# A change to a kernel

A Trainium2 kernel in raw Bass. Each change is traced through the code before it is run; then its result is given, and at the end why.

## The inputs

From the reference program:

~~~python
D_MODEL = 2048
BATCH = 1
SEQ = 256
DEPTH = 1
CTX_LEN = 256
GRID_W = 64
HEAD_DIM = 128
ATT_W = (3 * D_MODEL) // 4
N_Q_HEADS = ATT_W // HEAD_DIM
N_KV_HEADS = 4
Q_PER_KV = N_Q_HEADS // N_KV_HEADS
KV_W = N_KV_HEADS * HEAD_DIM
FNET_W = D_MODEL // 4
N_FNET_GROUPS = 4
FNET_GROUP = FNET_W // N_FNET_GROUPS
ROPE_THETA = 10000.0
ROPE_AXIS_DIM = HEAD_DIM // 2
ROPE_NFREQ = ROPE_AXIS_DIM // 2
Q_BLOCK = 128
EPS = 1e-6
OFF_Q = 0
OFF_K = OFF_Q + ATT_W
OFF_V = OFF_K + KV_W
OFF_ZA = OFF_V + KV_W
OFF_UB = OFF_ZA + ATT_W
OFF_ZB = OFF_UB + FNET_W
OFF_GA = OFF_ZB + FNET_W
OFF_GB = OFF_GA + D_MODEL
IN_W = OFF_GB + D_MODEL
R_ZA = 0
R_UB = OFF_UB - OFF_ZA
R_ZB = OFF_ZB - OFF_ZA
R_GA = OFF_GA - OFF_ZA
R_GB = OFF_GB - OFF_ZA
DEPTH_2 = 2
N_MIXERS = 2
N_SSD_LAYERS = (DEPTH_2 + 1) // 2
N_DSA_LAYERS = DEPTH_2 // 2
DN_ALPHA = (2.0 * DEPTH_2) ** 0.25
DN_BETA = (8.0 * DEPTH_2) ** -0.25
LN_EPS = 1e-5
RMS_EPS = 1e-6
SSD_EXPAND = 2
SSD_D_INNER = SSD_EXPAND * D_MODEL
def setup_inputs(seed=0):
    out = dict(first_inputs(seed))
    for name, value in second_inputs(seed + 1).items():
        if name != "x":
            out[name + "_2"] = value
    return out
def setup_inputs(seed=0):
    import zlib
    import numpy as np
    out = dict(_drawn_inputs(seed))
    spreads = {}
    factors = {'ctx': 3.193,
     'b_ada': 7.295,
     'norm_g': 8.0,
     'q_norm_g': 8.0,
     'k_norm_g': 8.0,
     'final_g': 4.876,
     'ssd_conv_b_2': 5.303,
     'ssd_d_skip_2': 25.742,
     'ssd_norm_g_2': 7.802,
     'dsa_q_norm_g_2': 8.0,
     'dsa_kv_norm_g_2': 8.0}
    for name, (base, spread) in spreads.items():
        noise = np.random.default_rng([zlib.crc32(name.encode()), seed]).standard_normal(out[name].shape)
        drawn = base * np.exp(spread * noise) if base else spread * noise
        out[name] = __import__('jax').numpy.asarray(drawn.astype(out[name].dtype))
    for name, factor in factors.items():
        out[name] = (out[name] * factor).astype(out[name].dtype)
    return out
~~~

## The kernel

This version passes the check below. Parts that the changes do not touch are left out, as marked.

~~~python
from contextlib import ExitStack
import numpy as np
import concourse.bass as bass
from concourse import mybir
F32 = mybir.dt.float32
F32R = mybir.dt.float32r
ALU = mybir.AluOpType
ACT = mybir.ActivationFunctionType
AX_X = mybir.AxisListType.X
ds = bass.ds
P = 128
L = 256
TT = L // P
D = 2048
KD = D // P
CB = 512
# ... lines 17 to 20 left out
ATT_SCALE = DH ** -0.5
COL_Q, COL_K, COL_V, COL_ZA, COL_UB, COL_ZB, COL_GA, COL_GB = 0, 1536, 2048, 2560, 4096, 4608, 5120, 7168
G, R, HD, NS = 8, 8, 64, 128
SSD_IN = 10304
ALPHA = 4.0 ** 0.25
# ... lines 26 to 30 left out
T_ID = 0
T_TRI = T_ID + 128
# ... lines 33 to 39 left out
T_W = T_DFTC + 256
T_TX = T_ROPE
# ... lines 42 to 49 left out
V_W = 374
RAW = 4
SPLIT = 4
HI2 = 4096
# ... lines 54 to 59 stand in the diff
    t[:, T_ID:T_ID + 128] = np.eye(P)
    tri = (i[:, None] <= i[None, :]).astype(np.float32)
    t[:, T_TRI:T_TRI + 384] = np.concatenate([tri, np.ones((P, P)), tri], 1)
    t[:, T_NEG:T_NEG + 128] = np.where(i[None, :] > i[:, None], NEG, 0.0)
# ... lines 64 to 72 left out
        for tt in range(TT):
# ... lines 74 to 90 left out
def tile_list():
    tiles = []
    def blocks(seg, n, per, dmas=1, width=CB):
        for b in range(n):
            for j in range(per):
                tiles.append((seg, b, j, dmas, width))
    blocks("ada", 8, 4)
    blocks("in", 10, 4)
    blocks("gate_a", 4, 4)
    blocks("gate_b", 4, 8)
    blocks("proj", 4, 4)
# ... lines 102 to 109 stand in the diff
    blocks("idx_q", 2, 1)
    blocks("lat_gate", 6, 4)
    for b in range(8):
        tiles.append(("head_q", b, 0, 1, CB))
        tiles.append(("head_kv", b, 0, 4, CB))
    blocks("lat_out", 4, 8)
    return tiles
def build(nc, a, out, acs_dram):
    TILES = tile_list()
    NU = 2 * len(TILES)
    FIRST = {}
# ... lines 121 to 124 left out
    def linear(f, n, step, i):
        if isinstance(i, int):
            return f(n + step * i)
        return f(n) + i * (f(n + step) - f(n))
    def width(unit):
# ... lines 130 to 136 stand in the diff
                    seg == "in" and b in (1, 5, 6, 7, 8, 9))
                BLOCKS.append((seg, "act" if scalar else "dve"))
# ... lines 139 to 144 stand in the diff
        n = BI[seg]
        if isinstance(b, int):
            return freed_count(BLOCKS[n + b][1], n + b)
        return freed_count(BLOCKS[n][1], n) + b
    def ready(seg, b=0):
        per = 2 * (1 + max(t[2] for t in TILES if t[0] == seg))
        return 2 * FIRST[seg] + per + per * b
    with ExitStack() as ctx:
# ... lines 153 to 158 left out
        raw = nc.alloc_sbuf_tensor_at("raw", [P, RAW, 4, CB], F32, offset=at)
# ... lines 160 to 165 left out
        actf = nc.alloc_sbuf_tensor_at("actf", [P, 2 * KD * L], F32, offset=at)
        at += 2 * KD * L * 4
        gated = nc.alloc_sbuf_tensor_at("gated", [P, 2, 32, L], F32R, offset=at)
        gatedf = nc.alloc_sbuf_tensor_at("gatedf", [P, 2 * 32 * L], F32, offset=at)
# ... lines 170 to 173 left out
        side = nc.alloc_sbuf_tensor_at("side", [P, 4096], F32, offset=at)
        at += 4096 * 4
        tables = nc.alloc_sbuf_tensor_at("tables", [P, T_W], F32, offset=at)
# ... lines 177 to 181 left out
        t1 = nc.alloc_sbuf_tensor_at("t1", [P, 256], F32, offset=at)
# ... lines 183 to 185 left out
        sm = nc.alloc_sbuf_tensor_at("sm", [P, 96], F32, offset=at)
        at += 96 * 4
        arena = ctx.enter_context(nc.sbuf_tensor("arena", [P, (at - nc.sbuf_base) // 4], F32))
        ident = tables[:, T_ID:T_ID + 128]
        tx = tables[:, T_TX:T_TX + 1792]
        ps = ctx.enter_context(nc.psum_tensor("ps", [P, 8, 512], F32))
        raw_landed = [sem(f"raw_landed{s}") for s in range(RAW)]
        hi_done = sem("hi_done")
        lo_done = sem("lo_done")
        units_used = sem("units_used")
        act_freed = sem("act_freed")
        dve_freed = sem("dve_freed")
        def tile_source(seg, b, j):
            def rows(w, k0, c0, n=CB, chunks=4):
                return w[k0:k0 + chunks * P, :].rearrange("(c p) n -> p c n", p=P)[:, :, ds(c0, n)]
            k0 = j * 512
# ... lines 202 to 217 left out
            if seg == "out":
                return [(0, 4, rows(a["w_out"], k0, b * CB))]
            if seg == "ssd_x":
                return [(0, 4, rows(a["ssd_w_in_2"], k0, b * CB + 4096))]
            if seg == "ssd_bc":
# ... lines 223 to 228 stand in the diff
                return [(0, 4, rows(a["dsa_w_in_2"], k0, 512, 336))]
            if seg == "idx_q":
                return [(0, 4, rows(a["dsa_w_idx_q_2"], 0, b * CB))]
            if seg == "lat_gate0":
# ... lines 233 to 244 left out
        def each(engine, turns, body):
            body(0)
            if turns > 1:
                with engine.Fori(1, turns) as i:
                    body(i)
# ... lines 250 to 271 left out
        S = {n: sem(n) for n in names}
        block = ctx.enter_context(nc.Block())
        @block.sync
        def _(sp):
            def load(n, b, i=0, step=0):
                seg, _, j, _, w = TILES[n]
                if n >= RAW or not isinstance(i, int):
                    sp.wait_ge(lo_done, 2 * (n - RAW) + 2 + 2 * step * i)
                for c0, c, src in tile_source(seg, b, j):
                    sp.dma_start(raw[:, n % RAW, c0:c0 + c, :w], src).then_inc(raw_landed[n % RAW], 16)
            def segment(seg, per, nblocks):
                n0 = FIRST[seg]
                def two(i):
                    for k in range(2):
                        for j in range(per):
                            load(n0 + k * per + j, 2 * i + k, i, 2 * per)
                each(sp, nblocks // 2, two)
            segment("ada", 4, 8)
            for n in range(FIRST["in"], FIRST["gate_a"]):
                load(n, TILES[n][1])
            segment("gate_a", 4, 4)
            segment("gate_b", 8, 4)
            segment("proj", 4, 4)
# ... lines 295 to 309 stand in the diff
            def heads(i):
                for k in range(2):
                    for j in range(2):
                        load(FIRST["head_q"] + 2 * k + j, 2 * i + k, i, 4)
# ... lines 314 to 316 left out
        def _(e):
            def split(u, i=0, step=0):
                t, h = u // 2, u % 2
                w = width(u)
                if h == 0:
                    e.wait_ge(raw_landed[t % RAW], linear(landed, t, step // 2, i))
                if u >= SPLIT:
                    e.wait_ge(units_used, linear(lambda v: v - SPLIT + 1, u, step, i))
                e.activation(w_hi[:, u % SPLIT, :, :w], raw[:, t % RAW, 2 * h:2 * h + 2, :w],
                             ACT.Copy).then_inc(hi_done, 1)
            def splits(u0, n, i=0, step=0):
                for u in range(u0, u0 + n):
                    if u < NU:
                        split(u, i, step)
            def fixed():
                e.wait_ge(S["small_loaded"], 16 * 13)
            def segment(seg, per, nblocks, epilogue):
                u0 = 2 * FIRST[seg]
                def two(i):
                    for k in range(2):
                        splits(u0 + (k * per * 2) + 4, 2 * per, i, 4 * per)
                        epilogue(2 * i + k, k)
                last_apart(e, seg, nblocks // 2, two)
# ... lines 340 to 408 left out
            for b in range(6):
# ... lines 410 to 412 left out
                if b in (0, 2, 3, 4):
                    for tt in range(4 if b == 0 else 2):
                        bank = tt if b == 0 else (0 if b % 2 == 0 else 2) + tt
# ... lines 416 to 437 left out
            def kv_turn(kv):
                def ahead(m):
                    if isinstance(kv, int):
                        split(u0 + 48 + 8 * kv + m)
                    else:
                        split(u0 + 48 + m, kv, 8)
                def exps(j):
                    e.wait_ge(S["max_ready"], 3 * kv + j + 1)
                    e.wait_ge(S["probs_turned"], 3 * kv + j)
                    for tt in range(2):
                        e.activation(probs[:, tt * 512:(tt + 1) * 512], ps[:, 4 + tt, :], ACT.Exp,
                                     bias=sm[:, 58 + tt:59 + tt], scale=ATT_SCALE,
# ... lines 450 to 453 left out
                def high(j):
# ... lines 455 to 532 left out
            def conv_silu(dst, nb, b):
                for n in range(2):
# ... lines 535 to 539 left out
                    e.activation(dst[:, n * 512:(n + 1) * 512], tx[:, n * 512:(n + 1) * 512],
                                 ACT.Silu).then_inc(S["conv_silu"], 1)
            def x_tokens(b, k):
                e.wait_ge(S["xt_turned"], b + 1)
                fixed()
                e.activation(gatedf[:, ds(1024 * b, 1024)].rearrange("p (b c) -> p b c", b=2),
                             ps[:, 4 + 2 * k:6 + 2 * k, :], ACT.Copy).then_inc(S["xt_copied"], 1)
# ... lines 547 to 556 left out
            def conv_bc(i):
                for k in range(2):
# ... lines 559 to 564 left out
                    conv_silu(side[:, ds(b * 1024, 1024)], 8, b)
            each(e, 2, conv_bc)
            def dt_splits(u0):
# ... lines 568 to 574 stand in the diff
                e.activation(tx[0:64, 512:768], tx[0:64, 256:512], ACT.Exp, scale=-1.0).then_inc(S["dt_act"], 1)
                splits(u0 + 1, 1)
# ... lines 577 to 604 stand in the diff
                    e.wait_ge(S["acs_staged"], g + 1)
                    e.wait_ge(S["y_mm"], g)
                for h in range(4 * n, 4 * n + 4):
                    for tt in range(2):
                        o = h * 384 + tt * 256
                        w = 256 - tt * 128
                        ins = e.activation(ex[:, o:o + w], rb[:, h * 256 + tt * 128:h * 256 + 256], ACT.Relu,
                                           scale=-1.0, bias=sm[:, 76 + tt * 8 + h:77 + tt * 8 + h])
                ins.then_inc(S["diff_ready"], 1)
# ... lines 614 to 654 stand in the diff
                e.wait_ge(rstd, 1)
                for q in range(4):
                    for n in range(2):
                        piece = x[:, n, q * 512:(q + 1) * 512]
                        e.activation(piece, piece, ACT.Identity, scale=sm[:, 44 + n:45 + n],
                                     bias=sm[:, 46 + n:47 + n]).then_inc(act_sem, 1)
# ... lines 661 to 664 left out
            e.wait_ge(units_used, ready("lat_q"))
            for n in range(2):
                e.activation(tx[:, n * 512:(n + 1) * 512], ps[:, n, :], ACT.Copy).then_inc(act_freed if n == 1 else S["half_read"], 1)
            splits(u0 + 12, 8)
            e.wait_ge(units_used, ready("lat_kv"))
            for n in range(2):
                e.activation(tx[:, 1024 + n * 336:1360 + n * 336], ps[:, 2 + n, 0:336], ACT.Copy).then_inc(act_freed if n == 1 else S["half_read"], 1)
            e.wait_ge(act_freed, freed("lat_kv"))
            lats = [tx[:, 0:512], tx[:, 512:1024], tx[:, 1024:1280], tx[:, 1360:1616]]
            for n, v in enumerate(lats):
                if n:
                    e.wait_ge(S["lat_sq"], n)
                e.activation(t0[:, 0:512 if n < 2 else 256], v, ACT.Square, accum_out=sm[:, 32 + n:33 + n]).then_inc(S["lat_sq"], 1)
            def gate_silu(seg, first):
                def go(b, k):
                    e.wait_ge(units_used, ready(seg, b))
# ... lines 681 to 715 left out
            def heads_turn(t, k, ahead, i, softmax=True, project=True):
# ... lines 717 to 730 left out
                def high(h):
# ... lines 732 to 775 left out
        def _(e):
            def split(u, i=0, step=0):
                t, h = u // 2, u % 2
                w = width(u)
                e.wait_ge(hi_done, linear(lambda v: v + 1, u, step, i))
                e.tensor_tensor(w_lo[:, u % SPLIT, :, :w], raw[:, t % RAW, 2 * h:2 * h + 2, :w],
                                w_hi[:, u % SPLIT, :, :w].bitcast(F32), ALU.subtract).then_inc(lo_done, 1)
            def splits(u0, n, i=0, step=0):
                for u in range(u0, u0 + n):
                    if u < NU:
                        split(u, i, step)
            def segment(seg, per, nblocks, epilogue):
                u0 = 2 * FIRST[seg]
                def two(i):
                    for k in range(2):
                        splits(u0 + (k * per * 2) + 4, 2 * per, i, 4 * per)
                        epilogue(2 * i + k, k)
                last_apart(e, seg, nblocks // 2, two)
# ... lines 794 to 909 left out
                def ahead(m):
                    if isinstance(kv, int):
                        split(u0 + 48 + 8 * kv + m)
                    else:
                        split(u0 + 48 + m, kv, 8)
# ... lines 915 to 1055 left out
            def dt_splits(u0):
                def step(ins):
                    ins.then_inc(S["dt_step"], 1)
                e.wait_ge(S["dt_act"], 1)
                step(e.scalar_tensor_tensor(out=mag, in0=y, scalar=-1.0, in1=y, op0=ALU.mult, op1=ALU.max))
                splits(u0, 1)
                e.wait_ge(S["dt_act"], 3)
# ... lines 1063 to 1071 left out
                e.wait_ge(S["dt_act"], 4)
# ... lines 1073 to 1077 left out
                splits(u0 + 3, 1)
                e.wait_ge(S["dt_step"], 8)
                step(e.tensor_scalar(adt, dt, sm[0:64, 66:67], -1.0, ALU.mult, ALU.mult))
                e.wait_ge(S["dt_step"], 9)
# ... lines 1082 to 1176 stand in the diff
                    for tt in range(2):
                        v = x[:, tt, ds(512 * b, 512)]
                        e.scalar_tensor_tensor(out=v, in0=v, scalar=ALPHA, in1=ps[:, 2 * k + tt, :], op0=ALU.mult,
                                               op1=ALU.add).then_inc(dve_freed if tt else S[name], 1)
                return go
            def layer_norm(dve, stats, act_sem, rstd, rows):
# ... lines 1183 to 1186 left out
                e.tensor_scalar(sm[:, 38:40], sm[:, 33:37:2], LN_EPS, None, ALU.add).then_inc(stats, 1)
# ... lines 1188 to 1192 left out
                e.wait_ge(rows, 32)
                for q in range(4):
# ... lines 1195 to 1198 left out
                    for n in range(2):
                        e.wait_ge(dve, 11 + 4 * q + n + 1)
                        v = x[:, n, q * 512:(q + 1) * 512]
                        e.tensor_tensor(v, v, side[:, D + q * 512:D + (q + 1) * 512], ALU.add).then_inc(dve, 1)
# ... lines 1203 to 1219 left out
            for c in range(6):
                bank, o = (4 + c // 2, (c % 2) * 256) if c < 4 else (6, (c - 4) * 256)
# ... lines 1222 to 1232 left out
            bias = side[:, 3456:3840]
# ... lines 1234 to 1338 left out
            add = residual("lat_out", "half_read")
# ... lines 1340 to 1345 left out
        def _(e):
            def fixed():
                e.wait_ge(S["small_loaded"], 16 * 13)
            def bc(dst, src, done):
                e.dma_start(dst, src.partition_broadcast(P)).then_inc(done, 16)
# ... lines 1351 to 1362 left out
            e.wait_ge(act_freed, freed("in", 1))
# ... lines 1364 to 1367 left out
            bc(side[:, D:2 * D], a["final_g"], S["final_loaded"])
            e.wait_ge(dve_freed, freed("out", 3))
            e.wait_ge(S["out_step"], 8)
            bc(t0[:, 384:448], a["ssd_d_skip_2"], S["rows_loaded"])
# ... lines 1372 to 1388 stand in the diff
                              t1[:, 0:128].rearrange("p (t h) -> p t h", t=2)[:, :, ds(8 * g, 8)]).then_inc(S["acs_staged"], 1)
                e.wait_ge(S["cb_ready"], g)
                fixed()
                e.tensor_copy(tx[:, 1024:1280], side[:, ds(256 * g, 256)]).then_inc(S["b_staged"], 1)
                e.wait_ge(S["y_lo"], 4 * g)
                fixed()
                e.tensor_copy(sm[:, 72:76], vec[:, ds(4 * g + V_SSDG, 4)]).then_inc(S["g_staged"], 1)
            each(e, G, stage_scan)
            e.wait_ge(S["cb_ready"], G)
# ... lines 1398 to 1400 left out
            e.wait_ge(units_used, 2 * FIRST["lat_out"])
# ... lines 1402 to 1409 left out
        def _(e):
            def unit(u, i, step, body):
                e.wait_ge(lo_done, linear(lambda v: v + 1, u, step, i))
                for c in range(2):
                    last = body(c, u % SPLIT)
                last.then_inc(units_used, 1)
            def tokens_out(banks, left, kc, slot, c, first, last, w=CB):
                for bank, (hi, lo) in zip(banks, left):
                    e.matmul(ps[:, bank, :w], hi, w_hi[:, slot, c, :w], start=first, stop=False)
                    e.matmul(ps[:, bank, :w], hi, w_lo[:, slot, c, :w], start=False, stop=False)
                    ins = e.matmul(ps[:, bank, :w], lo, w_hi[:, slot, c, :w], start=False, stop=last)
                return ins
# ... lines 1422 to 1430 left out
            def tok(src, kc, tt):
                return src[:, 0, kc, tt * P:(tt + 1) * P], src[:, 1, kc, tt * P:(tt + 1) * P]
            def gemm(u0, n, src, bank, by_token, i=0, step=0, w=CB, kc0=0, starts=True, ends=True, after=None):
                for m in range(n):
                    def body(c, slot, m=m):
                        kc = kc0 + 2 * m + c
                        if after is not None and kc % 4 == 0:
                            e.wait_ge(after, kc // 4 + 1)
                        first, last = starts and m == 0 and c == 0, ends and m == n - 1 and c == 1
                        if by_token:
                            return tokens_out((bank, bank + 1), (tok(src, kc, 0), tok(src, kc, 1)), kc, slot, c, first, last, w)
                        return features_out(bank, src[:, 0, kc, :], src[:, 1, kc, :], slot, c, first, last)
                    unit(u0 + m, i, step, body)
            def pair_free(n, i=0):
                for sem_, who in ((act_freed, "act"), (dve_freed, "dve")):
                    if n >= 2 and isinstance(i, int) and freed_count(who, n + 2 * i - 2):
                        e.wait_ge(sem_, freed_count(who, n + 2 * i - 2))
            def segment(seg, per, nblocks, body):
                n0 = BI[seg]
                who = BLOCKS[n0][1]
# ... lines 1451 to 1476 left out
            def modulation(b, k, i, u0, step, cols=cols, bank=0, m0=0, n=8):
                for m in range(m0, m0 + n):
                    def body(c, slot, m=m):
                        kc = 2 * m + c
                        e.matmul(ps[:, bank + 2 * k, :], cols[:, kc, :], w_hi[:, slot, c, :], start=kc == 0, stop=False)
                        return e.matmul(ps[:, bank + 2 * k, :], cols[:, kc, :], w_lo[:, slot, c, :], start=False, stop=kc == 15)
# ... lines 1483 to 1523 left out
                        def body(c, slot, m=m, b=b):
                            kc = 2 * m + c
                            return tokens_out([4 * b + t for t in range(4)],
                                              [tok(act, kc, 0), tok(act, kc, 1), tok(gated, kc, 0), tok(gated, kc, 1)],
                                              kc, slot, c, kc == 0, kc == 15)
# ... lines 1529 to 1643 left out
            e.wait_ge(act_freed, freed("gate_b", 3))
# ... lines 1645 to 1649 left out
            e.wait_ge(dve_freed, freed("proj", 3))
# ... lines 1651 to 1659 left out
                    if q >= 2:
                        e.wait_ge(low_done, q - 1)
                    turn4(lambda c, tt: x[:, tt, c * P:(c + 1) * P], q, 4 + 2 * (q % 2)).then_inc(done, 1)
# ... lines 1663 to 1679 stand in the diff
                e.wait_ge(S["xt_copied"], b)
                for fc in range(4):
                    for tt in range(2):
# ... lines 1683 to 1692 left out
            def bc_block(b, k, i, u0, step):
# ... lines 1694 to 1696 left out
                gemm(u0 + 4, 4, act, 2 * k, False, i, step, kc0=8, starts=False)
            segment("ssd_x", 4, 8, x_block)
            segment("ssd_bc", 4, 4, bc_block)
# ... lines 1700 to 1765 stand in the diff
            gemm(u0, 8, act, 0, True, after=S["x3_lo"])
            pair_free(BI["lat_kv"])
            gemm(u0 + 8, 8, act, 2, True, w=336)
# ... lines 1769 to 1789 left out
            e.wait_ge(act_freed, freed("idx_q", 1))
            for h in range(16):
# ... lines 1792 to 1795 left out
                bank = 4 + h % 4
# ... lines 1797 to 1901 left out
    acs = nc.dram_tensor("acs_dram", (64, L), F32, kind="Internal").ap()
# ... lines 1903 to 1905 left out
~~~

## The check

Each version is built for the chip and then run in the instruction-level simulator with its race detector on. The run must end, and the outputs must be finite and agree with the reference within bounds. A version can fail by a data race, a semaphore race, a deadlock, NaN or inf, wrong values, a read of memory that it has not written, or a refusal by the build. The simulator fills memory that was never written with NaN and refuses most reads of bytes that still belong to an earlier tile. The race detector takes semaphore waits and drains, with what follows from them, as order. Queue order serves between TensorE's matmuls and transposes, except in the row-tile case below; on another engine it does not order a compute instruction's write after an earlier compute instruction's read, whatever the distance. It also counts as data races, when nothing orders them, two engines on one PSUM bank and 32-partition quadrant, reads included; two matmuls from different row tiles of one tiling mode into one bank and quadrant; and two Pool instructions in which different Q7 cores both read or both write the same 16 partitions, the cores being counted from each operand's start partition. A wait on an engine's compute instruction covers its earlier compute instructions. Most reads of SBUF or PSUM bytes last written under another tensor's name are refused, padding included.

## Change 1, to the kernel above

~~~diff
--- before.py
+++ after.py
@@ -54,6 +54,10 @@
 LO = 8192
 LO2 = 12288
 SPARE = 14336
+ZS = LO
+EX = LO + 2048
+RB = LO + 5120
+YL = 28
 def make_tables():
     t = np.zeros((P, T_W), np.float32)
     i = np.arange(P)
@@ -102,8 +106,9 @@
     blocks("out", 4, 4)
     blocks("ssd_x", 8, 4)
     blocks("ssd_bc", 4, 4)
-    blocks("ssd_z", 8, 4)
-    blocks("ssd_out", 32, 1)
+    blocks("ssd_z", 2, 4)
+    blocks("ssd_zo", 6, 8)
+    blocks("ssd_out", 8, 1)
     blocks("lat_q", 1, 4)
     blocks("lat_kv", 1, 4, 1, 336)
     blocks("lat_gate0", 2, 4)
@@ -130,7 +135,11 @@
         return TILES[unit // 2][4]
     BLOCKS = []
     for seg, _, _, _, _ in TILES:
-        if seg not in ("head_q", "head_kv") and all(seg != s for s, _ in BLOCKS):
+        if seg == "ssd_zo" and all(seg != s for s, _ in BLOCKS):
+            for _ in range(6):
+                BLOCKS.append((seg, "act"))
+                BLOCKS.extend([(seg, "dve")] * 4)
+        elif seg not in ("head_q", "head_kv") and all(seg != s for s, _ in BLOCKS):
             nb = 1 + max(t[1] for t in TILES if t[0] == seg)
             for b in range(nb):
                 scalar = seg in ("gate_a", "gate_b", "ssd_z", "lat_q", "lat_kv", "lat_gate0", "idx_q", "lat_gate") or (
@@ -139,6 +148,12 @@
     BI = {}
     for n, (seg, _) in enumerate(BLOCKS):
         BI.setdefault(seg, n)
+    Z_FREED = sum(1 for seg, who in BLOCKS[:BI["ssd_z"]] if who == "act")
+    OUT_FREED = sum(1 for seg, who in BLOCKS[:BI["ssd_z"]] if who == "dve")
+    def z_freed(b):
+        return Z_FREED + 1 + b
+    def out_freed(n):
+        return OUT_FREED + 1 + n
     def freed_count(engine, n):
         return sum(1 for _, who in BLOCKS[:n + 1] if who == engine)
     def freed(seg, b=0):
@@ -223,6 +238,8 @@
                 return [(0, 4, rows(a["ssd_w_in_2"], k0, b * CB + 8192))]
             if seg == "ssd_z":
                 return [(0, 4, rows(a["ssd_w_in_2"], k0, b * CB))]
+            if seg == "ssd_zo" and j < 4:
+                return [(0, 4, rows(a["ssd_w_in_2"], k0, b * CB + 2 * CB))]
             if seg == "lat_q":
                 return [(0, 4, rows(a["dsa_w_in_2"], k0, 0))]
             if seg == "lat_kv":
@@ -295,15 +312,21 @@
             segment("out", 4, 4)
             segment("ssd_x", 4, 8)
             segment("ssd_bc", 4, 4)
-            segment("ssd_z", 4, 8)
-            def out_group(g):
+            segment("ssd_z", 4, 2)
+            def out_tile(n, g, t, i, step):
                 w = a["ssd_w_out_2"].rearrange("(g c p) n -> p g c n", p=P, c=4)
+                sp.wait_ge(lo_done, 2 * (n - RAW) + 2 + 2 * step * i)
+                sp.dma_start(raw[:, n % RAW:n % RAW + 1, :, :],
+                             w[:, ds(g, 1), :, t * CB:(t + 1) * CB]).then_inc(raw_landed[n % RAW], 16)
+            def scan_loads(i):
+                n0 = FIRST["ssd_zo"]
+                for j in range(4):
+                    load(n0 + j, i, i, 8)
                 for t in range(4):
-                    n = FIRST["ssd_out"] + t
-                    sp.wait_ge(lo_done, 2 * (n - RAW) + 2 + 8 * g)
-                    sp.dma_start(raw[:, n % RAW:n % RAW + 1, :, :],
-                                 w[:, ds(g, 1), :, t * CB:(t + 1) * CB]).then_inc(raw_landed[n % RAW], 16)
-            each(sp, G, out_group)
+                    out_tile(n0 + 4 + t, i, t, i, 8)
+            each(sp, 6, scan_loads)
+            for t in range(8):
+                out_tile(FIRST["ssd_out"] + t, 6 + t // 4, t % 4, 0, 0)
             for n in range(FIRST["lat_q"], FIRST["lat_gate"]):
                 load(n, TILES[n][1])
             segment("lat_gate", 4, 6)
@@ -568,7 +591,7 @@
                 e.wait_ge(S["rows_loaded"], 16 * 5)
                 e.wait_ge(S["conv_silu"], 24)
                 e.wait_ge(S["dt_mm"], 1)
-                e.activation(tx[0:64, 0:256], ps[0:64, 4, 0:256], ACT.Identity, bias=sm[0:64, 65:66]).then_inc(S["dt_act"], 1)
+                e.activation(tx[0:64, 0:256], ps[0:64, 6, 0:256], ACT.Identity, bias=sm[0:64, 65:66]).then_inc(S["dt_act"], 1)
                 e.activation(sm[0:64, 66:67], sm[0:64, 64:65], ACT.Exp).then_inc(S["dt_act"], 1)
                 splits(u0, 1)
                 e.wait_ge(S["dt_step"], 1)
@@ -577,28 +600,16 @@
                 e.wait_ge(S["dt_step"], 2)
                 e.activation(tx[0:64, 1024:1280], tx[0:64, 768:1024], ACT.Ln).then_inc(S["dt_act"], 1)
                 splits(u0 + 2, 6)
-            def z_two(i):
-                for k in range(2):
-                    ahead = 2 * FIRST["ssd_z"] + 8 * k + 4
-                    if k == 0 and isinstance(i, int):
-                        dt_splits(ahead)
-                    elif isinstance(i, int):
-                        splits(ahead, 4)
-                        e.activation(x[:, :, :], x[:, :, :], ACT.Copy, scale=ALPHA).then_inc(S["x_scaled"], 1)
-                        splits(ahead + 4, 4)
-                    else:
-                        splits(ahead, 8, i, 16)
-                    b = 2 * i + k
-                    e.wait_ge(units_used, ready("ssd_z", b))
-                    for n in range(2):
-                        fixed()
-                        e.activation(gatedf[:, ds(b * 1024 + LO + n * 512, 512)], ps[:, 2 * k + n, :],
-                                     ACT.Silu).then_inc(act_freed if n == 1 else S["half_read"], 1)
-            each(e, 4, z_two)
-            ex = actf[:, 1024:4096]
-            rb = actf[:, 5120:7168]
+            Z0 = 2 * FIRST["ssd_z"]
+            ZO = 2 * FIRST["ssd_zo"]
             U0 = 2 * FIRST["ssd_out"]
-            e.wait_ge(units_used, ready("ssd_z", 7))
+            ex = gatedf[:, EX:EX + 3072]
+            rb = gatedf[:, RB:RB + 2048]
+            def z_silu(k, used):
+                e.wait_ge(units_used, used)
+                for n in range(2):
+                    e.activation(gatedf[:, ZS + k * 1024 + n * 512:ZS + k * 1024 + (n + 1) * 512], ps[:, 4 + n, :],
+                                 ACT.Silu).then_inc(act_freed if n == 1 else S["half_read"], 1)
             def decay(g, n):
                 if n == 0:
                     e.wait_ge(S["r_loaded"], 16 * g + 16)
@@ -614,41 +625,72 @@
                 e.wait_ge(S["diff_ready"], 2 * g + n + 1)
                 part = ex[:, n * 1536:(n + 1) * 1536]
                 e.activation(part, part, ACT.Exp, scale=-1.0).then_inc(S["decay_ready"], 1)
-            def scan_turn(g):
-                def ahead(m):
-                    if not isinstance(g, int) or g > 0:
-                        split(U0 - 8 + m, g, 8)
-                decay(g, 1)
-                for m in range(4, 8):
-                    ahead(m)
+            def y_squares(g):
                 e.wait_ge(S["y_step"], 4 * g + 2)
                 for n in range(2):
                     if n == 1:
                         e.wait_ge(S["y_act"], 3 * g + 1)
-                    e.activation(ps[:, 7, :], tx[:, n * 512:(n + 1) * 512], ACT.Square,
+                    e.activation(ps[:, 6 + n, :], tx[:, n * 512:(n + 1) * 512], ACT.Square,
                                  accum_out=sm[:, 32 + n:33 + n]).then_inc(S["y_act"], 1)
-                ahead(8)
+            def y_root(g):
                 e.wait_ge(S["y_step"], 4 * g + 3)
                 e.activation(sm[:, 40:42], sm[:, 36:38], ACT.Sqrt).then_inc(S["y_act"], 1)
+            def y_scale(g):
                 e.wait_ge(S["y_step"], 4 * g + 4)
                 for n in range(2):
                     part = tx[:, n * 512:(n + 1) * 512]
                     e.activation(part, part, ACT.Copy, scale=sm[:, 44 + n:45 + n]).then_inc(S["y_ready"], 1)
-                ahead(9)
+            def y_high(g, o=0):
                 e.wait_ge(S["g_staged"], g + 1)
                 for c in range(4):
                     if c % 2 == 0:
                         e.wait_ge(S["y_turned"], 2 * g + 1 + c // 2)
-                    e.activation(act[:, 0, c, :], ps[:, 5 + c // 2, (c % 2) * 256:(c % 2) * 256 + 256], ACT.Copy,
+                    e.activation(gated[:, 0, o + c, :], ps[:, 6 + c // 2, (c % 2) * 256:(c % 2) * 256 + 256], ACT.Copy,
                                  scale=sm[:, 72 + c:73 + c]).then_inc(S["y_hi"], 1)
-                ahead(10)
-                ahead(11)
-                if not isinstance(g, int) or g < G - 1:
-                    decay(g + 1, 0)
+            dt_splits(Z0 + 4)
+            z_silu(0, ready("ssd_z", 0))
+            splits(Z0 + 12, 4)
             decay(0, 0)
-            each(e, G - 1, scan_turn)
-            scan_turn(G - 1)
-            splits(U0 + 60, 8)
+            e.activation(x[:, :, :], x[:, :, :], ACT.Copy, scale=ALPHA).then_inc(S["x_scaled"], 1)
+            splits(Z0 + 16, 2)
+            decay(0, 1)
+            splits(Z0 + 18, 2)
+            z_silu(1, ready("ssd_z", 1))
+            y_squares(0)
+            y_root(0)
+            y_scale(0)
+            decay(1, 0)
+            decay(1, 1)
+            def scan_turn(g, k, i):
+                def ahead(m, n=1):
+                    splits(ZO + 16 * k + m, n, i, 32)
+                ahead(4, 4)
+                y_high(g - 1)
+                ahead(8, 4)
+                z_silu(k, ZO + 16 * k + 8 + 32 * i)
+                y_squares(g)
+                ahead(12)
+                y_root(g)
+                ahead(13)
+                y_scale(g)
+                ahead(14)
+                decay(g + 1, 0)
+                ahead(15)
+                ahead(16)
+                decay(g + 1, 1)
+                ahead(17, 3)
+            def scan_two(i):
+                scan_turn(2 * i + 1, 0, i)
+                scan_turn(2 * i + 2, 1, i)
+            each(e, 3, scan_two)
+            y_high(6)
+            splits(U0 + 4, 2)
+            y_squares(7)
+            y_root(7)
+            y_scale(7)
+            splits(U0 + 6, 4)
+            y_high(7, 4)
+            splits(U0 + 10, 10)
             def layer_norm(stats, act_sem, rstd):
                 e.wait_ge(stats, 1)
                 e.activation(sm[:, 40:42], sm[:, 38:40], ACT.Sqrt).then_inc(act_sem, 1)
@@ -1082,95 +1124,123 @@
                 step(e.tensor_tensor_scan(acs, dd, adt, 0.0, ALU.mult, ALU.add))
                 splits(u0 + 4, 4)
                 e.wait_ge(S["dt_turned"], 1)
-                e.tensor_copy(t1[:, :], ps[:, 5, 0:256]).then_inc(S["dt_ready"], 1)
-            def z_two(i):
-                for k in range(2):
-                    ahead = 2 * FIRST["ssd_z"] + 8 * k + 4
-                    if k == 0 and isinstance(i, int):
-                        dt_splits(ahead)
-                    else:
-                        splits(ahead, 8, i, 16)
-            each(e, 4, z_two)
-            e.wait_ge(act_freed, freed("ssd_z", 7))
-            e.wait_ge(units_used, ready("ssd_z", 7))
-            e.wait_ge(S["xt_copied"], 8)
-            e.wait_ge(S["x_scaled"], 1)
-            e.wait_ge(S["acs_stored"], 16)
-            ex = actf[:, 1024:4096]
-            xdt = actf[:, 7168:8192]
+                e.tensor_copy(t1[:, :], ps[:, 7, 0:256]).then_inc(S["dt_ready"], 1)
+            Z0 = 2 * FIRST["ssd_z"]
+            ZO = 2 * FIRST["ssd_zo"]
+            U0 = 2 * FIRST["ssd_out"]
+            ex = gatedf[:, EX:EX + 3072]
             cbm = t0[:, 0:384]
-            U0 = 2 * FIRST["ssd_out"]
-            def add_out(t, g):
-                n = 4 * g - 4 + t
-                e.wait_ge(units_used, ready("ssd_out", n))
-                e.wait_ge(dve_freed, freed("ssd_out", n - 4))
-                v = x[:, :, t * 512:(t + 1) * 512]
-                e.tensor_tensor(v, ps[:, 2 * (t % 2):2 * (t % 2) + 2, :], v, ALU.add).then_inc(dve_freed, 1)
-            def scan_turn(g):
-                def ahead(m):
-                    if not isinstance(g, int):
-                        split(U0 - 8 + m, g, 8)
-                def add(t):
-                    if not isinstance(g, int):
-                        add_out(t, g)
-                def masked(n):
-                    e.wait_ge(S["decay_ready"], 2 * g + n + 1)
-                    v = ex[:, n * 1536:(n + 1) * 1536].rearrange("p (h l) -> p h l", h=4)
-                    e.tensor_tensor(v, v, cbm.unsqueeze(1).to_broadcast([P, 4, 384]), ALU.mult).then_inc(S["m_ready"], 1)
+            yb = tx[:, 0:1024]
+            def masked(g, n):
+                if n == 0:
+                    e.wait_ge(S["cb_ready"], g + 1)
+                    e.wait_ge(S["m_ready"], 2 * g)
+                    e.tensor_tensor(cbm, ps[:, 0, 0:384], tables[:, T_TRI:T_TRI + 384], ALU.mult).then_inc(S["cb_masked"], 1)
+                    e.wait_ge(S["cb_masked"], g + 1)
+                e.wait_ge(S["decay_ready"], 2 * g + n + 1)
+                v = ex[:, n * 1536:(n + 1) * 1536].rearrange("p (h l) -> p h l", h=4)
+                e.tensor_tensor(v, v, cbm.unsqueeze(1).to_broadcast([P, 4, 384]), ALU.mult).then_inc(S["m_ready"], 1)
+            def weighted(g):
                 v = gatedf[:, ds(1024 * g, 1024)].rearrange("p (t h d) -> p t h d", t=2, d=HD)
-                yb = tx[:, 0:1024]
                 dt = t1[:, 128:256].rearrange("p (t h) -> p t h", t=2)
-                e.wait_ge(S["y_mm"], g)
-                e.tensor_tensor(xdt.rearrange("p (t h d) -> p t h d", t=2, d=HD), v,
-                                dt[:, :, ds(8 * g, 8)].unsqueeze(3).to_broadcast([P, 2, R, HD]),
-                                ALU.mult).then_inc(S["xdt_step"], 1)
-                e.wait_ge(S["cb_ready"], g + 1)
-                e.wait_ge(S["m_ready"], 2 * g)
-                e.tensor_tensor(cbm, ps[:, 4, 0:384], tables[:, T_TRI:T_TRI + 384], ALU.mult).then_inc(S["cb_masked"], 1)
-                e.wait_ge(S["cb_masked"], g + 1)
-                masked(0)
-                masked(1)
-                ahead(4)
-                ahead(5)
                 e.wait_ge(S["y_turned"], 2 * g)
                 e.tensor_tensor(yb.rearrange("p (t h d) -> p t h d", t=2, d=HD), v,
                                 t0[:, ds(8 * g + 384, 8)].unsqueeze(1).unsqueeze(3).to_broadcast([P, 2, R, HD]),
                                 ALU.mult).then_inc(S["xdt_step"], 1)
-                add(0)
-                ahead(6)
-                ahead(7)
-                add(1)
+                e.wait_ge(S["xdt_step"], 2 * g + 1)
+                e.tensor_tensor(v, v, dt[:, :, ds(8 * g, 8)].unsqueeze(3).to_broadcast([P, 2, R, HD]),
+                                ALU.mult).then_inc(S["xdt_step"], 1)
+            def y_gated(g, k):
                 e.wait_ge(S["y_mm"], g + 1)
-                e.wait_ge(S["xdt_step"], 2 * g + 2)
-                e.tensor_tensor(yb.rearrange("p (b c) -> p b c", b=2), ps[:, 5:7, :], yb.rearrange("p (b c) -> p b c", b=2),
+                e.tensor_tensor(yb.rearrange("p (b c) -> p b c", b=2), ps[:, 6:8, :], yb.rearrange("p (b c) -> p b c", b=2),
                                 ALU.add).then_inc(S["y_step"], 1)
                 e.wait_ge(S["y_step"], 4 * g + 1)
-                e.tensor_tensor(yb, yb, gatedf[:, ds(1024 * g + LO, 1024)], ALU.mult).then_inc(S["y_step"], 1)
-                ahead(8)
+                e.wait_ge(act_freed, z_freed(g))
+                e.tensor_tensor(yb, yb, gatedf[:, ZS + k * 1024:ZS + (k + 1) * 1024], ALU.mult).then_inc(S["y_step"], 1)
+            def y_mean(g):
                 e.wait_ge(S["y_act"], 3 * g + 2)
                 e.tensor_scalar(sm[:, 36:38], sm[:, 32:34], 1.0 / 512, EPS, ALU.mult, ALU.add).then_inc(S["y_step"], 1)
+            def y_rstd(g):
                 e.wait_ge(S["y_act"], 3 * g + 3)
                 e.reciprocal(sm[:, 44:46], sm[:, 40:42]).then_inc(S["y_step"], 1)
-                ahead(9)
+            def y_low(g, oh=0, o=YL):
+                for c in range(4):
+                    e.wait_ge(S["y_hi"], 4 * g + 1 + c)
+                    e.scalar_tensor_tensor(out=gated[:, 1, o + c, :],
+                                           in0=ps[:, 6 + c // 2, (c % 2) * 256:(c % 2) * 256 + 256],
+                                           scalar=sm[:, 72 + c:73 + c], in1=gated[:, 0, oh + c, :].bitcast(F32),
+                                           op0=ALU.mult, op1=ALU.subtract).then_inc(S["y_lo"], 1)
+            dt_splits(Z0 + 4)
+            splits(Z0 + 12, 8)
+            e.wait_ge(S["xt_copied"], 8)
+            e.wait_ge(S["acs_stored"], 16)
+            masked(0, 0)
+            masked(0, 1)
+            weighted(0)
+            y_gated(0, 0)
+            y_mean(0)
+            y_rstd(0)
+            e.wait_ge(S["x_scaled"], 1)
+            def scan_turn(g, k, i):
+                def ahead(m, n=1):
+                    splits(ZO + 16 * k + m, n, i, 32)
+                def add(t):
+                    e.wait_ge(units_used, ZO + 16 * k + 10 + 2 * t + 32 * i)
+                    e.wait_ge(dve_freed, out_freed(4 * g - 8 + t))
+                    v = x[:, :, t * 512:(t + 1) * 512]
+                    e.tensor_tensor(v, ps[:, 2 * (t % 2):2 * (t % 2) + 2, :], v, ALU.add).then_inc(dve_freed, 1)
+                masked(g, 0)
+                masked(g, 1)
+                ahead(4, 4)
+                weighted(g)
+                y_low(g - 1)
+                ahead(8, 4)
+                y_gated(g, (k + 1) % 2)
+                ahead(12)
+                y_mean(g)
+                ahead(13)
+                add(0)
+                y_rstd(g)
+                ahead(14, 2)
+                add(1)
+                ahead(16, 2)
                 add(2)
-                for c in range(4):
-                    if c % 2 == 0:
-                        e.wait_ge(S["y_hi"], 4 * g + 2 + c)
-                    e.scalar_tensor_tensor(out=act[:, 1, c, :], in0=ps[:, 5 + c // 2, (c % 2) * 256:(c % 2) * 256 + 256],
-                                           scalar=sm[:, 72 + c:73 + c], in1=act[:, 0, c, :].bitcast(F32),
-                                           op0=ALU.mult, op1=ALU.subtract).then_inc(S["y_lo"], 1)
-                ahead(10)
-                ahead(11)
+                ahead(18, 2)
                 add(3)
-            each(e, G, scan_turn)
+            def scan_two(i):
+                scan_turn(2 * i + 1, 0, i)
+                scan_turn(2 * i + 2, 1, i)
+            each(e, 3, scan_two)
+            def add_last(n):
+                t = n % 4
+                e.wait_ge(units_used, U0 + 2 * (n - 24) + 2)
+                e.wait_ge(dve_freed, out_freed(n - 4))
+                v = x[:, :, t * 512:(t + 1) * 512]
+                e.tensor_tensor(v, ps[:, 2 * (t % 2):2 * (t % 2) + 2, :], v, ALU.add).then_inc(dve_freed, 1)
+            masked(7, 0)
+            masked(7, 1)
+            weighted(7)
+            y_low(6)
+            splits(U0 + 4, 2)
+            y_gated(7, 1)
+            y_mean(7)
+            add_last(24)
+            y_rstd(7)
+            splits(U0 + 6, 2)
+            add_last(25)
+            splits(U0 + 8, 2)
+            add_last(26)
+            y_low(7, 4, 0)
+            splits(U0 + 10, 2)
+            add_last(27)
             def piece_stats(q, seg, b, dve):
-                e.wait_ge(dve_freed, freed(seg, b))
+                e.wait_ge(dve_freed, freed(seg, b) if seg != "ssd_out" else out_freed(24 + b))
                 for n in range(2):
                     e.bn_stats(t0[:, n * 24 + q * 6:n * 24 + q * 6 + 6], x[:, n, q * 512:(q + 1) * 512]).then_inc(dve, 1)
             for t in range(4):
-                splits(U0 + 60 + 2 * t, 2)
-                add_out(t, G)
-                piece_stats(t, "ssd_out", 28 + t, S["ln_dve"])
+                splits(U0 + 12 + 2 * t, 2)
+                add_last(28 + t)
+                piece_stats(t, "ssd_out", 4 + t, S["ln_dve"])
             def residual(seg, name):
                 def go(b, k):
                     e.wait_ge(units_used, ready(seg, b))
@@ -1372,17 +1442,17 @@
             e.dma_start(sm[0:64, 64:65], a["ssd_a_log_2"].rearrange("(h o) -> h o", o=1)).then_inc(S["rows_loaded"], 16)
             e.dma_start(sm[0:64, 65:66], a["ssd_dt_bias_2"].rearrange("(h o) -> h o", o=1)).then_inc(S["rows_loaded"], 16)
             for n in range(2):
-                e.dma_start(gatedf[:, LO + 4096 + n * 512:LO + 4608 + n * 512].rearrange("p (c h) -> p c h", c=8),
+                e.dma_start(gatedf[:, LO + YL * 256 + n * 512:LO + YL * 256 + (n + 1) * 512].rearrange("p (c h) -> p c h", c=8),
                             a["ssd_w_in_2"][n * 1024:(n + 1) * 1024, 10240:10304].rearrange("(c p) h -> p c h", p=P)
                             ).then_inc(S["rows_loaded"], 16)
             e.wait_ge(S["dt_step"], 10)
             e.dma_start(acs_dram, tx[0:64, 256:512]).then_inc(S["acs_stored"], 16)
             e.wait_ge(S["acs_stored"], 16)
-            e.wait_ge(units_used, ready("ssd_z", 7))
-            e.wait_ge(S["conv_silu"], 24)
+            e.wait_ge(S["dt_ready"], 1)
+            e.wait_ge(S["xt_copied"], 8)
             def stage_scan(g):
                 e.wait_ge(S["diff_ready"], 2 * g)
-                e.dma_start(actf[:, 5120:7168], acs_dram[ds(8 * g, 8), :].rearrange("h l -> (h l)").partition_broadcast(P)
+                e.dma_start(gatedf[:, RB:RB + 2048], acs_dram[ds(8 * g, 8), :].rearrange("h l -> (h l)").partition_broadcast(P)
                             ).then_inc(S["r_loaded"], 16)
                 fixed()
                 e.tensor_copy(sm[:, 76:92].rearrange("p (t h) -> p t h", t=2),
@@ -1663,17 +1733,17 @@
             e.wait_ge(S["gate_ready"], 1)
             turn_x(S["normed2"], 2, 2, S["x2_lo"], S["x2_turned"])
             def dt_product():
-                w = gatedf[:, LO + 4096:LO + 5120]
+                w = gatedf[:, LO + YL * 256:LO + YL * 256 + 1024]
                 for kc in range(KD):
                     for v in range(2):
-                        ins = e.matmul(ps[0:64, 4, 0:256], w[:, kc * 64:(kc + 1) * 64], act[:, v, kc, :].bitcast(F32),
+                        ins = e.matmul(ps[0:64, 6, 0:256], w[:, kc * 64:(kc + 1) * 64], act[:, v, kc, :].bitcast(F32),
                                        start=kc == 0 and v == 0, stop=kc == KD - 1 and v == 1)
                 ins.then_inc(S["dt_mm"], 1)
             def turn_dt():
                 e.wait_ge(S["dt_step"], 10)
                 for n in range(4):
                     o = (256, 384, 1536, 1664)[n]
-                    ins = e.transpose(ps[:, 5, n * 64:(n + 1) * 64], tx[0:64, o:o + P], ident[0:64, 0:64])
+                    ins = e.transpose(ps[:, 7, n * 64:(n + 1) * 64], tx[0:64, o:o + P], ident[0:64, 0:64])
                 ins.then_inc(S["dt_turned"], 1)
             def turn_group(b, k):
                 e.wait_ge(S["conv_silu"], 2 * b + 2)
@@ -1700,66 +1770,85 @@
             e.wait_ge(S["rows_loaded"], 16 * 5)
             e.wait_ge(S["xt_copied"], 8)
             dt_product()
-            def z_block(b, k, i, u0, step):
-                gemm(u0, 8, act, 2 * k, True, i, step)
-                if k == 0 and isinstance(i, int):
-                    turn_dt()
-            segment("ssd_z", 4, 8, z_block)
-            ex = actf[:, 1024:4096]
+            Z0 = 2 * FIRST["ssd_z"]
+            ZO = 2 * FIRST["ssd_zo"]
+            U0 = 2 * FIRST["ssd_out"]
+            ex = gatedf[:, EX:EX + 3072]
             bst = tx[:, 1024:1280]
-            xdt = actf[:, 7168:8192]
-            U0 = 2 * FIRST["ssd_out"]
-            e.wait_ge(act_freed, freed("ssd_z", 7))
-            def out_tile(t, g):
-                n = 4 * g - 4 + t
-                e.wait_ge(dve_freed, freed("ssd_out", n - 2))
-                bank = 2 * (t % 2)
-                for m in range(2):
-                    def body(c, slot, m=m):
-                        kc = 2 * m + c
-                        return tokens_out((bank, bank + 1), (tok(act, kc, 0), tok(act, kc, 1)), kc, slot, c, kc == 0, kc == 3)
-                    if t == 0:
-                        e.wait_ge(S["y_lo"], 4 * g - 2 + 2 * m)
-                    if isinstance(g, int):
-                        unit(U0 - 8 + 8 * g + 2 * t + m, 0, 0, body)
-                    else:
-                        unit(U0 - 8 + 2 * t + m, g, 8, body)
-            def scan_turn(g):
-                later = not isinstance(g, int)
+            def group_products(g):
                 e.wait_ge(S["b_staged"], g + 1)
                 e.wait_ge(S["cb_masked"], g)
-                e.matmul(ps[:, 4, 0:256], bst[:, 0:P], side[:, ds(256 * g + 2048, 256)], start=True, stop=True)
-                e.matmul(ps[:, 4, 256:384], bst[:, P:2 * P], side[:, ds(256 * g + 2048 + P, P)],
+                e.matmul(ps[:, 0, 0:256], bst[:, 0:P], side[:, ds(256 * g + 2048, 256)], start=True, stop=True)
+                e.matmul(ps[:, 0, 256:384], bst[:, P:2 * P], side[:, ds(256 * g + 2048 + P, P)],
                          start=True, stop=True).then_inc(S["cb_ready"], 1)
-                if later:
-                    out_tile(0, g)
-                    out_tile(1, g)
-                e.wait_ge(S["xdt_step"], 2 * g + 1)
+            def y_product(g):
+                e.wait_ge(S["xdt_step"], 2 * g + 2)
                 e.wait_ge(S["y_lo"], 4 * g)
+                xdt = gatedf[:, ds(1024 * g, 1024)]
                 for n in range(2):
                     e.wait_ge(S["m_ready"], 2 * g + n + 1)
                     for h in range(4 * n, 4 * n + 4):
                         cs = slice(h * HD, (h + 1) * HD)
                         m = ex[:, h * 384:(h + 1) * 384]
-                        e.matmul(ps[:, 5, cs], m[:, 0:128], xdt[:, h * HD:(h + 1) * HD], start=True, stop=True)
-                        e.matmul(ps[:, 6, cs], m[:, 128:256], xdt[:, h * HD:(h + 1) * HD], start=True, stop=False)
-                        ins = e.matmul(ps[:, 6, cs], m[:, 256:384], xdt[:, 512 + h * HD:512 + (h + 1) * HD],
-                                       start=False, stop=True)
+                        x0, x1 = xdt[:, h * HD:(h + 1) * HD], xdt[:, 512 + h * HD:512 + (h + 1) * HD]
+                        e.matmul(ps[:, 6, cs], m[:, 0:128], x0, start=True, stop=True)
+                        e.matmul(ps[:, 7, cs], m[:, 128:256], x0, start=True, stop=False)
+                        ins = e.matmul(ps[:, 7, cs], m[:, 256:384], x1, start=False, stop=True)
                 ins.then_inc(S["y_mm"], 1)
-                if later:
-                    out_tile(2, g)
-                    out_tile(3, g)
+            def y_turn(g):
                 e.wait_ge(S["y_ready"], 2 * g + 2)
                 for c in range(4):
                     for tt in range(2):
                         o = tt * 512 + c * P
-                        ins = e.transpose(ps[:, 5 + c // 2, (c % 2) * 256 + tt * P:(c % 2) * 256 + (tt + 1) * P],
+                        ins = e.transpose(ps[:, 6 + c // 2, (c % 2) * 256 + tt * P:(c % 2) * 256 + (tt + 1) * P],
                                           tx[:, o:o + P], ident)
                     if c % 2 == 1:
                         ins.then_inc(S["y_turned"], 1)
-            each(e, G, scan_turn)
+            def out_tile(t, g, u0, i, step, high=0, low=YL):
+                n = 4 * g + t
+                e.wait_ge(dve_freed, out_freed(n - 2))
+                bank = 2 * (t % 2)
+                for m in range(2):
+                    def body(c, slot, m=m):
+                        kc = 2 * m + c
+                        left = [(gated[:, 0, high + kc, tt * P:(tt + 1) * P],
+                                 gated[:, 1, low + kc, tt * P:(tt + 1) * P]) for tt in range(2)]
+                        return tokens_out((bank, bank + 1), left, kc, slot, c, kc == 0, kc == 3)
+                    if t == 0:
+                        e.wait_ge(S["y_lo"], 4 * g + 2 + 2 * m)
+                    unit(u0 + 2 * t + m, i, step, body)
+            pair_free(BI["ssd_z"])
+            gemm(Z0, 8, act, 4, True)
+            turn_dt()
+            group_products(0)
+            e.wait_ge(act_freed, z_freed(0))
+            gemm(Z0 + 8, 8, act, 4, True)
+            y_product(0)
+            def scan_turn(g, k, i):
+                u0 = ZO + 16 * k
+                e.wait_ge(dve_freed, out_freed(4 * g - 6))
+                group_products(g)
+                e.wait_ge(act_freed, z_freed(g))
+                gemm(u0, 4, act, 4, True, i, 32, ends=False)
+                y_turn(g - 1)
+                gemm(u0 + 4, 4, act, 4, True, i, 32, kc0=8, starts=False)
+                y_product(g)
+                for t in range(4):
+                    out_tile(t, g - 1, u0 + 8, i, 32)
+            def scan_two(i):
+                scan_turn(2 * i + 1, 0, i)
+                scan_turn(2 * i + 2, 1, i)
+            each(e, 3, scan_two)
+            e.wait_ge(dve_freed, out_freed(22))
+            group_products(7)
+            y_turn(6)
+            y_product(7)
+            for t in range(3):
+                out_tile(t, 6, U0, 0, 0)
+            y_turn(7)
+            out_tile(3, 6, U0, 0, 0)
             for t in range(4):
-                out_tile(t, G)
+                out_tile(t, 7, U0 + 8, 0, 0, 4, 0)
             turn_x(S["ln_dve"], 15, 4, S["x3_lo"], S["x3_turned"])
             u0 = 2 * FIRST["lat_q"]
             pair_free(BI["lat_q"])
~~~

### Trace

1. The diff in order.
- Constants: ZS=8192, EX=10240, RB=13312, YL=28, all inside `gatedf`.
- Tiles and counts: `ssd_z` 2x4, `ssd_zo` 6x8 and `ssd_out` 8x1, with `BLOCKS`, `z_freed` and `out_freed`.
- Sync: `scan_loads` and `out_tile` fill `raw`.
- Scalar: dt reads bank 6; `z_silu` reads banks 4-5; `decay`, `y_squares`, `y_root`, `y_scale`, `y_high` and new turns.
- Vector: dt copy from bank 7; `masked`, `weighted`, `y_gated`, `y_low`, `add`, tail.
- Pool: dt weights move to LO+YL*256, `RB` moves into `gatedf`, start waits change.
- Tensor: dt in banks 6 and 7, CB in bank 0, z in banks 4-5, y in banks 6-7, out tiles in banks 0-3, left operands from `gated`.

2. Do the `gatedf` regions overlap? The tensor has 16384 elements. The x groups take 0..8191, ZS takes 8192..10239, EX takes 10240..13311, RB takes 13312..15359. `gated[:, 1, 28:32]` starts at 8192+28*256=15360 and ends at 16384, the same place as the dt weights. `y_low(0)` follows `dt_product` by a long chain. The regions are disjoint.

3. Do unit numbers agree? Z0 spans 16 units, so ZO=Z0+16 and U0=ZO+96. The splits before the loop end at Z0+19=ZO+3. Turns cover ZO+4 to ZO+99=U0+3. The tail covers U0+4 to U0+19 on Scalar (2, 4, 10) and on Vector (2, 2, 2, 2, then 4x2). Out tile t in a turn ends at count u0+10+2t, which `add` waits for. Sync waits advance by 16 units per `ssd_zo` block, matching eight tiles. All counts agree.

4. Are z slots and banks 4-5 ordered? `z_silu(0, ready("ssd_z", 0))` makes `z_freed(0)`. Turn g computes z of group g+1 after waiting `z_freed(g)`. Turn 1 writes slot 0 after `y_squares(0)` waited for `y_step` 2, so `y_gated(0, 0)` has read it. Turn 2 writes slot 1 after the slot's reader `y_gated(1, 1)`. Group 7 reads slot 1, so `y_low(7, 4, 0)` may write `gated[:, 1, 0:4]`, slot 0, last read for group 6. This closes.

5. Can bank 0 clash between CB and out tiles? Before `group_products(g)` the engine waits `out_freed(4g-6)`, the add of the previous turn's t=2 tile, which used banks 0-1. For g=1 this is `out_freed(-2)`, already met. Next, out tile 0 overwrites bank 0 while `masked` reads it? `y_product(g)` waits `m_ready` 2g+1 first, and that follows `cb_masked` g+1. For the first CB product, `pair_free(BI["ssd_z"])` covers the earlier block in bank 0. Ordered.

6. Do `weighted` and `y_high` destroy x data too early? `weighted(g)` reads v into yb, waits `xdt_step` 2g+1, then scales v in place; `y_product` waits 2g+2. `y_high(g-1)` writes `gated[:, 0, 0:4]`, elements 0..1023, group 0's x. In turn 1 it waits `y_turned` 1, and the transposes follow `y_product(0)` in Tensor order. `y_high(7, 4)` lands on group 1, long finished. The out-tile reads use the `gated` name that the halves were written under. No loss.

7. Is there a deadlock? Turn g, Tensor: units 0-3, `y_turn(g-1)`, units 4-7, `y_product(g)`, units 8-15. Scalar splits 4-7 need units 0-3; `y_high` needs the turn; splits 8-11 need units 4-7. Vector gives `weighted(g)` and `y_low(g-1)` before `y_gated(g)`. Then 12, mean, 13, root and rstd alternate: the root waits `y_step` 4g+3 after Vector split 12, and Vector split 13 waits Scalar split 13, issued after the root. `add(0)` needs only units 8 and 9. Pool `stage_scan(g+1)` needs `diff_ready` 2g+2 and the end of stage g, namely `y_lo` 4g, supplied earlier in turn g. In the prologue, stage 1's `b_staged` needs only `cb_ready` 1. No cycle appears; the tail follows the same pattern with `y_turn(7)` before the last out tile of group 6.

8. Do the removed Pool and Vector waits matter? Pool's `conv_silu` 24 wait is gone, but `dt_ready` 1 follows `dt_act` 1, which Scalar issued after waiting `conv_silu` 24. `acs_stored` 16 still guards tx[0:64, 256:512] before `weighted(0)`, and `x_scaled` precedes the first add. The order carries through.

9. Banks 6-7 under two readers remain. Scalar in `y_high` runs c=0..3, reading `ps[:, 6 + c // 2, ...]`, each with `.then_inc(S["y_hi"], 1)`, and waits `y_turned` only when c is even. Vector in `y_low` now has `e.wait_ge(S["y_hi"], 4 * g + 1 + c)` before reading `in0=ps[:, 6 + c // 2, ...]`. The removed form waited only at even c, for 4g+2+c in its own numbering.

10. By hand for g=0 in turn 1. Scalar c=0 reads bank 6 columns 0..255 and raises `y_hi` to 1. Vector's c=0 wait is 1, so it may read bank 6 at once. Scalar's c=1 has no further wait and reads bank 6 columns 256..511. Is there any edge between them? Vector c=0 does not wait for `y_hi` 2, and Scalar c=1 waits for nothing from Vector; `y_lo` is not waited on by Scalar here. The two reads are unordered. The old wait needed count 2 for c=0 and 4 for c=2, so each bank was finished by Scalar before Vector opened it. The pair c=2 and c=3 repeats this on bank 7, where Vector waits 3 while Scalar's c=3 is free to run.

11. Do disjoint columns excuse it? The Trainium skill's PSUM page states that a collision goes by bank and 32-partition quadrant, raises an error between Scalar and Vector even for reads against reads, and does not depend on the columns. Both instructions cover all 128 partitions, so all four quadrants are shared. The same fault repeats for every group up to `y_low(7, 4, 0)`.

12. Weighing: slots, bank reuse, units and progress all close on printed waits. The loosened `y_hi` wait leaves Scalar's odd-c read and Vector's even-c read unordered on banks 6 and 7, first met in turn 1, before any output is compared. The forecast is a data race reported as a PSUM bank conflict.

Verdict before the run: it fails with a data race (chance of passing: 4 in 100).

### Result

The version failed with a data race.

~~~text
PsumBankConflict: PSUM bank conflict (core 0): DVE READ(ps) and the earlier Activation READ(ps) both use PSUM bank 6, partitions 0-31, and nothing orders them: the earlier instruction is Activation instruction #695 and engine DVE is only synchronized with Activation instructions through #694.
Prior Instruction I-2566 : ACT Activation out=[dt.float32r@gated_54_set+256:[[16384, 128], [1, 256]]] in=[dt.float32@ps_set+3328:[[4096, 128], [1, 256]], 0, dt.float32@sm_64_set+73:[[96, 128], [1, 1]], 0] func=ActivationFunctionType.Copy  update:S[y_hi]++1
Current Instruction I-6045 : DVE TensorScalarPtr wait:S[y_hi]>=1 out=[dt.float32r@gated_54_set+15360:[[16384, 128], [1, 256]]] in=[dt.float32@ps_set+3072:[[4096, 128], [1, 256]], dt.float32@sm_64_set+72:[[96, 128], [1, 1]], dt.float32@gated_54_set:[[16384, 128], [1, 256]]] op0=AluOpType.mult reverse0=False op1=AluOpType.subtract reverse1=False apply_transpose=False is_tensor_scalar_addr=False is_scalar_tensor_tensor=True is_tensor_tensor_scan=False negate_second_output=False  update:S[y_lo]++1
~~~

## Trying a fix

Step 10 found this. Activation I-2566 is `y_high` c=1 (bank 6, columns 256..511, #695). DVE I-6045 is `y_low` c=0, whose `y_hi` wait of 1 covers only #694. The wait must count both Scalar reads of a bank, also for bank 7.

~~~diff
--- before.py
+++ after.py
@@ -1166,5 +1166,6 @@
             def y_low(g, oh=0, o=YL):
                 for c in range(4):
-                    e.wait_ge(S["y_hi"], 4 * g + 1 + c)
+                    if c % 2 == 0:
+                        e.wait_ge(S["y_hi"], 4 * g + 2 + c)
                     e.scalar_tensor_tensor(out=gated[:, 1, o + c, :],
                                            in0=ps[:, 6 + c // 2, (c % 2) * 256:(c % 2) * 256 + 256],
~~~

Vector now waits for 4g+2 before bank 6 and 4g+4 before bank 7, so both Scalar reads of each bank are finished. Odd c needs no wait of its own. Scalar reaches those counts on `y_turned` alone, without `y_lo`, so no cycle appears, and `y_low(7, 4, 0)` is mended too. The remaining risk is a second fault in the new pipeline that the early stop hid; slots, banks and unit counts recount cleanly, which favours a pass. Chance of passing: 80 in 100.

The patched version passed the check.

The run confirms that waiting for both Scalar reads of a bank removes the conflict, and it meets no second fault; the patched version was not run on a chip. The patch cures the fault and gives up only the per-piece overlap in `y_low`. In the forecast, "on `y_turned` alone" is false: `y_high` also waits `g_staged` g+1, which Pool raises after `y_lo` 4g. That count belongs to earlier groups, so no cycle follows.

## Why change 1 failed

The deciding rule is in the check's description and the Trainium skill's PSUM page: two engines on one bank and quadrant conflict, reads and disjoint columns included. Before the change, the wait for `4 * g + 2 + c` at even `c` kept Vector out until Scalar had finished the bank.

A chip would be harmed whenever the reads overlap: the skill page measured Scalar-read against Vector-read raising `PSUM_COLLISION`, status 1004, with mostly wrong data for the readers.

The trace in hindsight. The forecast before the first run was right, and steps 9 to 11 decided it. Step 7 has two false phrases. "needs only units 8 and 9": `add(0)` also waits `out_freed(4 * g - 8 + t)` on `dve_freed`. "needs only `cb_ready` 1": `stage_scan(1)` also waits `diff_ready` 2, which `decay(0, 1)` raises, so the finding of no cycle stands. The patched version keeps the regions, slots, unit counts and out-tile banks of steps 2 to 8 and meets no race or deadlock in the simulator; a pass there settles nothing about a chip.

To carry over. When a change makes a consumer's semaphore wait finer on PSUM pieces, check that every access by another engine to the same bank and quadrant is still ordered before or after the consumer's access; covering the piece's own columns is not enough, even when both sides only read.
